# A change to a kernel

A Trainium2 kernel in raw Bass. Each change is traced through the code before it is run; then its result is given, and at the end why.

## The inputs

From the reference program:

~~~python
D_MODEL = 1024
BATCH = 1
SEQ = 1024
DEPTH = 1
DEC_BATCH = 8
DEC_SEQ = 1
PAST_LEN = 8192
PAGE_SIZE = 128
E_CONV = D_MODEL
E_POOL = D_MODEL
CONV_WIDTH = 31
CONV_BUF = CONV_WIDTH - 1
POOL_WINDOWS = (2, 4, 8, 16)
N_POOL_GROUPS = len(POOL_WINDOWS)
POOL_GROUP = E_POOL // N_POOL_GROUPS
POOL_BUF = max(POOL_WINDOWS) - 1
N_BRANCH = 2
D_IN = 3 * E_CONV + 2 * E_POOL + N_BRANCH * D_MODEL
RMS_EPS = 1e-6
LN_EPS = 1e-5
kernel_name = "conv_pool_gated_hybrid_step"
_drawn_inputs = setup_inputs
def setup_inputs(seed: int = 0) -> dict:
    key = jax.random.key(seed)
    ks = jax.random.split(key, 24)
    f32 = jnp.float32
    nrm = lambda k, s, sc: jax.random.normal(k, s, f32) * sc
    return {
        "x_prompt": nrm(ks[0], (BATCH, SEQ, D_MODEL), 1.0),
        "x_sample": nrm(ks[1], (DEC_BATCH, DEC_SEQ, D_MODEL), 1.0),
        "state_conv": nrm(ks[2], (DEPTH, DEC_BATCH, CONV_BUF, E_CONV), 1.0),
        "state_pool": nrm(ks[3], (DEPTH, DEC_BATCH, POOL_BUF, E_POOL), 1.0),
        "c_prompt": nrm(ks[4], (BATCH, D_MODEL), 1.0),
        "c_sample": nrm(ks[5], (DEC_BATCH, D_MODEL), 1.0),
        "w_ada": nrm(ks[6], (DEPTH, D_MODEL, 3 * D_MODEL), 0.5 * D_MODEL ** -0.5),
        "b_ada": nrm(ks[7], (DEPTH, 3 * D_MODEL), 0.01),
        "g_norm": 1.0 + nrm(ks[8], (DEPTH, D_MODEL), 0.02),
        "w_in": nrm(ks[9], (DEPTH, D_MODEL, D_IN), D_MODEL ** -0.5),
        "w_dw": nrm(ks[10], (DEPTH, CONV_WIDTH, E_CONV), CONV_WIDTH ** -0.5),
        "b_dw": nrm(ks[11], (DEPTH, E_CONV), 0.01),
        "ln_g": 1.0 + nrm(ks[12], (DEPTH, E_CONV), 0.02),
        "ln_b": nrm(ks[13], (DEPTH, E_CONV), 0.01),
        "w_a_out": nrm(ks[14], (DEPTH, E_CONV, D_MODEL), E_CONV ** -0.5),
        "w_grp": nrm(ks[15], (DEPTH, N_POOL_GROUPS, POOL_GROUP, POOL_GROUP), POOL_GROUP ** -0.5),
        "pool_scale": 1.0 + nrm(ks[16], (DEPTH, E_POOL), 0.1),
        "w_b_out": nrm(ks[17], (DEPTH, E_POOL, D_MODEL), E_POOL ** -0.5),
        "w_out": nrm(ks[18], (DEPTH, D_MODEL, D_MODEL), D_MODEL ** -0.5),
        "g_final": 1.0 + nrm(ks[19], (D_MODEL,), 0.02),
    }
def setup_inputs(seed=0):
    import zlib
    import numpy as np
    out = dict(_drawn_inputs(seed))
    spreads = {}
    factors = {'b_ada': 4.135,
     'g_norm': 2.839,
     'b_dw': 8.0,
     'ln_g': 8.0,
     'ln_b': 8.0,
     'pool_scale': 5.896,
     'g_final': 2.836}
    for name, (base, spread) in spreads.items():
        noise = np.random.default_rng([zlib.crc32(name.encode()), seed]).standard_normal(out[name].shape)
        drawn = base * np.exp(spread * noise) if base else spread * noise
        out[name] = __import__('jax').numpy.asarray(drawn.astype(out[name].dtype))
    for name, factor in factors.items():
        out[name] = (out[name] * factor).astype(out[name].dtype)
    return out
~~~

## The kernel

This version passes the check below. Parts that the changes do not touch are left out, as marked.

~~~python
from contextlib import ExitStack
import concourse.bass as bass
from concourse import mybir
F32 = mybir.dt.float32
F32R = mybir.dt.float32r
ACT = mybir.ActivationFunctionType
ALU = mybir.AluOpType
AX_X = mybir.AxisListType.X
P = 128
D = 1024
SEQ = 1024
NSAMP = 8
TOK = SEQ + NSAMP
CHUNKS = 3
CW = TOK // CHUNKS
KT = D // P
PAIRS = KT // 2
CONV_W = 31
CONV_BUF = CONV_W - 1
# ... lines 20 to 22 left out
NMOD = 1 + NSAMP
ADA_CHUNK = 512
ADA_BLOCKS = ADA_CHUNK // P
# ... lines 26 to 29 left out
TOKB = CW // TOKBS
# ... lines 31 to 37 left out
FIRST_JOBS = [("merge_a", 0), ("merge_a", 1), ("merge_b", 0), ("merge_b", 1)]
JOB_B = len(FIRST_JOBS)
# ... lines 40 to 42 left out
PAIR_ORDER = [
# ... lines 44 to 49 left out
N = len(PAIR_ORDER)
PAIR_OF = {pair: n for n, pair in enumerate(PAIR_ORDER)}
# ... lines 52 to 55 left out
STORED = {"conv_z": "silu_z", "merge_a": "sig_a", "merge_b": "sig_b"}
STORES = [n for n, (kind, _) in enumerate(PAIR_ORDER) if kind in STORED]
# ... lines 58 to 73 left out
ITEMS = item_table()
LAST = len(ITEMS)
AT = {item: q for q, item in enumerate(ITEMS)}
# ... lines 77 to 80 left out
    for q, (form, n) in enumerate(ITEMS):
# ... lines 82 to 95 left out
        slot = AT["P3", PAIR_OF["pool_in", g]] + 2
# ... lines 97 to 104 left out
POOL_OUT_AT = {(g, x): slot for slot, (g, x, step) in POOL_STEPS.items() if step == "out"}
POOL_HI_AT = {slot + 1: gx for gx, slot in POOL_OUT_AT.items()}
POOL_LO_AT = {slot + 3: gx for gx, slot in POOL_OUT_AT.items()}
# ... lines 108 to 113 stand in the diff
    for slot in range(LAST + 1):
        form, n = ITEMS[slot - 1] if slot else ("", 0)
        kind = PAIR_ORDER[n][0]
        if form in ("P5", "P3") or (kind == "glu_value" and form in ("P2", "P4")) or form == "MIX":
            clock = max(clock, late + slot * SLOT_COST)
            clock += COST["mix" if form == "MIX" else "half"]
            if kind == "glu_value" and form in ("P5", "P3"):
                clock += COST["half"]
        clock += COST["lo"]
        if slot in POOL_STEPS:
# ... lines 124 to 138 stand in the diff
            left[x] -= 1
            clock += cost
            last_x = x
# ... lines 142 to 144 left out
    while left[0] + left[1]:
        x = 1 - last_x if left[1 - last_x] else last_x
        rest.append((g, x))
        left[x] -= 1
        last_x = x
    return taps, rest
TAPS, REST_TAPS = tap_table()
# ... lines 152 to 157 stand in the diff
POOL_EXT_AT = {POOL_OUT_AT[g, 1] + 9: g for g in range(PAIRS)}
B_STORE_AT = {AT["MIX", n] + 9: gx for n, gx in MIX_IN.items()}
WARM_SUMS = 14
# ... lines 161 to 164 left out
WARM_FIRST = 4
WARM_FINAL = 6
SUMS_0_AT = 5
# ... lines 168 to 173 stand in the diff
    return 2 + s + 1 if s < JOB_B else s + 1
def raw_count(s):
    return 16 * (s // 2 + 1) if s < JOB_B else 16 * (s // 2)
def build(nc, t):
    with ExitStack() as ctx:
# ... lines 179 to 187 left out
        hf = at("hf", [2 * KT, TOK], F32, zone_h)
        gr = at("gr", [2 * KT, TOK], F32R, zone_g)
        gf = at("gf", [2 * KT, TOK], F32, zone_g)
        bf = at("bf", [KT, TOK], F32, zone_b)
# ... lines 192 to 203 left out
        conv_y = place("conv_y", [2, TOK], F32)
        conv_u = place("conv_u", [2, CONV_BUF + TOK], F32)
# ... lines 206 to 219 left out
        row_mean = place("row_mean", [TOK], F32)
        stage_lo = place("stage_lo", [2, TOK], F32)
# ... lines 222 to 227 left out
        par_all = place("par_all", [PAIRS, 2, N_PAR], F32)
# ... lines 229 to 236 left out
        mod = place("mod", [6, ADA_BLOCKS, NMOD], F32)
# ... lines 238 to 248 left out
        G_NORM, LN_G, LN_B, G_FINAL = range(4)
# ... lines 250 to 287 left out
        def sem(name):
            return ctx.enter_context(nc.semaphore(name))
# ... lines 290 to 300 left out
        b_loaded = [sem(f"b_loaded{i}") for i in range(3)]
        sigb_loaded = [sem(f"sigb_loaded{i}") for i in range(4)]
        y_loaded = [sem(f"y_loaded{i}") for i in range(4)]
# ... lines 304 to 306 left out
        stage_free = [sem(f"stage_free{i}") for i in range(4)]
        y_free = sem("y_free")
        conv_state_stored = sem("conv_state_stored")
        pool_state_stored = sem("pool_state_stored")
# ... lines 311 to 328 left out
        h_lo_done = sem("h_lo_done")
        h_full_done = sem("h_full_done")
# ... lines 331 to 339 left out
        pe_done = sem("pe_done")
# ... lines 341 to 345 left out
        item_done = sem("item_done")
# ... lines 347 to 349 left out
        c11_out = sem("c11_out")
        c12_out = sem("c12_out")
        c21_out = sem("c21_out")
        c22_out = sem("c22_out")
# ... lines 354 to 359 stand in the diff
        p_ready = sem("p_ready")
        p_hi_done = sem("p_hi_done")
        p_lo_done = sem("p_lo_done")
        y_summed = sem("y_summed")
        b_hi_done = sem("b_hi_done")
        b_lo_done = sem("b_lo_done")
# ... lines 366 to 389 left out
        dve_chain = sem("dve_chain")
        block = ctx.enter_context(nc.Block())
        @block.sync
        def _(sp):
            for n in range(4):
                sp.dma_start(bf[:, 2 * n:2 * n + 2, :], t["x_t"][:, 2 * n:2 * n + 2, :]).then_inc(x_loaded[n], 16)
# ... lines 396 to 404 left out
            sp.dma_start(par_all[:], t["par"]).then_inc(par_loaded, 16)
# ... lines 406 to 415 left out
            def store_y(g):
                for x in range(2):
                    sp.wait_ge(conv_done, 2 * g + x + 1)
                sp.dma_start(t["y_conv"][:, 2 * g:2 * g + 2], conv_y[:]).then_inc(y_free, 16)
            def state_moves(q):
                if q in CONV_STORE_AT:
                    g = CONV_STORE_AT[q]
                    sp.wait_ge(u_ready, 4 * g + 2)
                    sp.dma_start(t["conv_p"][:, 2 * g:2 * g + 2], conv_u[:, :, SEQ:SEQ + CONV_BUF]).then_inc(conv_state_stored, 16)
                    sp.dma_start(t["conv_s"][:, 2 * g:2 * g + 2], ext_conv[:, :, 1:CONV_W, :]).then_inc(conv_state_stored, 16)
# ... lines 426 to 430 left out
                if q in POOL_STORE_AT:
                    g = POOL_STORE_AT[q]
                    sp.wait_ge(u_ready, 4 * g + 4)
                    sp.dma_start(t["pool_p"][:, 2 * g:2 * g + 2], pool_u[:, :, 1 + SEQ:POOL_MAX + SEQ]).then_inc(pool_state_stored, 16)
# ... lines 435 to 440 left out
                if q in B_STORE_AT and B_STORE_AT[q][0] + 1 < PAIRS:
                    g, x = B_STORE_AT[q]
                    sp.wait_ge(mix_out, 2 * g + x + 1)
                    sp.dma_start(t["b"][:, 2 * g + x:2 * g + x + 1], stage_lo[:, x:x + 1, :]).then_inc(stage_free[x], 16)
# ... lines 445 to 447 left out
            for q in range(LAST):
# ... lines 449 to 462 left out
                elif form == "P4":
# ... lines 464 to 467 left out
            for q in range(LAST, LAST + 4):
                sp.wait_ge(item_lo, q - 3)
                s, half = (q - LAST) % 2, (q - LAST) // 2
# ... lines 471 to 500 stand in the diff
            load_main(JOB_B + 5)
            sp.wait_ge(y_sq_summed, KT - 1)
            sp.dma_start(hf[:, 0:KT, :], t["silu_z"]).then_inc(siluz_loaded, 16)
            for s in range(JOB_B + 6, JOB_A + 2):
                load_main(s)
            sp.wait_ge(pe_done, JOB_A)
            sp.dma_start(gf[:, KT:KT + 2, :], t["sig_a"][:, 0:2]).then_inc(siga_loaded[0], 16)
            sp.dma_start(gate_raw[:], t["w_ada"][4]).then_inc(gate_loaded, 16)
            load_main(JOB_A + 2)
            sp.dma_start(gf[:, KT + 2:2 * KT, :], t["sig_a"][:, 2:KT]).then_inc(siga_loaded[1], 16)
# ... lines 511 to 516 left out
            sp.wait_ge(pe_done, JOB_OUT)
            sp.dma_start(hf[:, 0:2, :], t["x_t"][:, 0:2]).then_inc(xres_loaded[0], 16)
            load_main(JOB_OUT + 3)
            sp.dma_start(hf[:, 2:KT, :], t["x_t"][:, 2:KT]).then_inc(xres_loaded[1], 16)
            for s in range(JOB_OUT + 4, JOBS):
                load_main(s)
            for n, (c, m0, m1) in enumerate(OUT_PARTS):
                sp.wait_ge(y_out_ready, n + 1)
                sp.dma_start(t["y"][:, m0:m1, cols(c)], hf[:, KT + m0:KT + m1, cols(c)]).then_inc(out_stored, 16)
            sp.wait_ge(out_stored, 16 * len(OUT_PARTS))
            sp.wait_ge(conv_state_stored, 32 * PAIRS)
            sp.wait_ge(pool_state_stored, 32 * PAIRS)
        @block.gpsimd
        def _(pool):
            nc.gpsimd.memset(c_act[:], 0.0).then_inc(c_padded, 1)
            nc.gpsimd.memset(ones[:], 1.0 / D)
# ... lines 533 to 538 stand in the diff
                    pool.wait_ge(item_done, AT["P1", 2 * c - 8] + 1)
                first = FIRST_PAIR_BLOCK + 4 * c
                tiles0, tiles1 = (t["w_main"][first + x:first + 4:2].rearrange("a p c -> p a c") for x in range(2))
# ... lines 542 to 547 left out
                pool.dma_start(s1, a22, accum_op=ALU.add).then_inc(sum_added, 16)
                pool.dma_start(s3, a11, accum_op=ALU.add).then_inc(sum_added, 16)
# ... lines 550 to 552 left out
                pool.dma_start(s2, a11, accum_op=ALU.add).then_inc(sum_added, 16)
                pool.wait_ge(sum_added, 64 * c + 48)
                pool.dma_start(s4, s2).then_inc(sum_copied, 16)
# ... lines 556 to 561 stand in the diff
                quad = slice(k % QUADS * QUAD, (k % QUADS + 1) * QUAD)
                return nc.tensor.matmul(bank[quad, :], c_act[:, k, :], w[:, k, :], start=(k < QUADS), stop=(k >= KT - QUADS),
                                        tile_position=(0, k % QUADS * QUAD))
            def modulation_turn(bank, rows):
                for j in range(ADA_BLOCKS):
                    last = nc.tensor.matmul(bank[:, j * NMOD:(j + 1) * NMOD], rows[:, j * P:(j + 1) * P], pick[:], start=True, stop=True)
# ... lines 568 to 681 left out
            def t_product(q, bank, form, start=False):
# ... lines 683 to 685 left out
                block_product(q, bank, tr[:, j, 0], tr[:, j, 1], start=start).then_inc(item_done, 1)
            for q in range(LAST):
                form, n = ITEMS[q]
                pe.wait_ge(item_lo, q + 1)
                if form == "P1":
# ... lines 691 to 694 left out
                    else:
                        pe.wait_ge(c21_out, n - 1)
                    if n - 1 in MIX_IN:
                        pe.wait_ge(mix_out, sum(m < n for m in MIX_IN))
                    block_product(q, bank_a(n), hr[:, 0:KH, HALVES[0]], hr[:, KT:KT + KH, HALVES[0]], start=True).then_inc(item_done, 1)
# ... lines 700 to 708 left out
                if form == "P2":
                    pe.wait_ge(seeded, n + 1)
                    block_product(q, bank_b, hr[:, KH:KT, HALVES[0]], hr[:, KT + KH:2 * KT, HALVES[0]]).then_inc(item_done, 1)
# ... lines 712 to 717 left out
                if form == "P3":
                    pe.wait_ge(c22_out, n + 1)
                    block_product(q, bank_c, hr[:, KH:KT, HALVES[1]], hr[:, KT + KH:2 * KT, HALVES[1]]).then_inc(item_done, 1)
                if form == "MIX":
                    g, x = MIX_IN[n]
                    pe.wait_ge(p_lo_done, 2 * g + 2)
                    pe.wait_ge(c21_out, n)
                    pe.wait_ge(c12_out, n)
                    block_product(q, bank_a(n - 1), pool_p[:, 0:2, HALVES[0]], pool_p[:, 2:4, HALVES[0]], n_k=2, start=True)
                    block_product(q, bank_c, pool_p[:, 0:2, HALVES[1]], pool_p[:, 2:4, HALVES[1]], n_k=2, start=True).then_inc(item_done, 1)
            def job(s_par, hi, lo, after_k=None, before_k=None):
                for k in range(KT):
                    if before_k:
                        before_k(k)
                    last = k_step(s_par, k, slice(k * P, (k + 1) * P), hi[k], lo[k], KT)
# ... lines 733 to 740 stand in the diff
                    token_sums(aux[:, 0, 0:CW], row_mean[:, cols(2)], mean_done)
            def var_sums(k):
                if k == 2:
# ... lines 744 to 750 left out
            def job_pairs(first, count, hi, lo):
                for s in range(first, first + count):
                    pe.wait_ge(w_lo_done, lo_count(s))
                    pe.wait_ge(dve_evac, s - 1 - JOB_B)
                    job(s % 2, hi, lo)
            def b_step(s, k):
                return k_step(s % 2, k, slice(k * P, (k + 1) * P), b_hi[k], b_lo[k], KT)
            pe.wait_ge(c11_out, N)
            pe.wait_ge(c21_out, N)
            pe.wait_ge(item_lo, LAST + 2)
            for k in range(KH):
                pe.wait_ge(b_lo_done, k + 1)
                for s in range(JOB_B, JOB_B + 2):
# ... lines 764 to 770 stand in the diff
                for k in range(KH, KT):
                    pe.wait_ge(b_lo_done, k + 1)
                    last = b_step(s, k)
                    if s == JOB_B:
                        mean_third(k)
                last.then_inc(pe_done, 1)
            for s in range(JOB_B + 2, JOB_B + 4):
                pe.wait_ge(w_lo_done, lo_count(s))
                pe.wait_ge(dve_evac, s - 1 - JOB_B)
                job(s % 2, b_hi, b_lo, after_k=var_sums if s == JOB_B + 3 else None)
            job_pairs(JOB_B + 4, 4, b_hi, b_lo)
            a_hi = [br[:, k, :] for k in range(KT)]
            a_lo = [hr[:, k, :] for k in range(KT)]
            def single(s, hi, lo, before_k=None):
                pe.wait_ge(w_lo_done, lo_count(s))
                pe.wait_ge(dve_evac, s - 1 - JOB_B)
# ... lines 787 to 799 left out
            gate_turn(0)
            gate_chunk(1)
            single(JOB_A + 4, a_hi, a_lo)
# ... lines 803 to 809 stand in the diff
            def token_columns(c, rows):
                for b in range(TOKBS):
                    for n, row in enumerate(rows):
                        t0 = c * CW + b * TOKB
                        last = nc.tensor.matmul(aux[0:TOKB, c % 2, b:b + 1], row[:, t0:t0 + TOKB], ones[:, 0:1],
                                                start=(n == 0), stop=(n == len(rows) - 1))
# ... lines 816 to 823 left out
            def last_product(c, s, after_k={}):
                if c == 0:
                    pe.wait_ge(w_lo_done, lo_count(s))
                    pe.wait_ge(dve_evac, s - 1 - JOB_B)
# ... lines 828 to 831 left out
                last.then_inc(pe_done, 1)
# ... lines 833 to 852 left out
        def _(act):
            def split_hi(slot, n, loaded):
                act.wait_ge(raw_full[slot], loaded)
                nc.scalar.activation(w_hi[:, slot, 0:n], w_raw[:, slot, 0:n], ACT.Copy).then_inc(w_hi_done, 1)
# ... lines 857 to 863 left out
            def ada_out(q):
# ... lines 865 to 867 left out
                nc.scalar.activation(ada_rows[:, q % 2, :], ada_bank[q], ACT.Copy).then_inc(ada_rows_ready, 1)
            def h_hi(e):
                q, j = e // 2, e % 2
                act.wait_ge(h_scaled, e + 1)
                nc.scalar.activation(hr[:, e, 0:SEQ], bf[:, e, 0:SEQ], ACT.Identity, bias=mod[:, q, j, 0:1]).then_inc(h_hi_done, 1)
# ... lines 873 to 878 stand in the diff
                nc.scalar.activation(w_hi[:, s, n], w_raw[:, s, n], ACT.Copy).then_inc(w_hi_done, 1)
            for e in range(KT):
                act.wait_ge(x_loaded[e // 2], 16)
                nc.scalar.activation(hf[:, e, :], bf[:, e, :], ACT.Square).then_inc(x_squared, 1)
            first_split(0, 0)
            act.wait_ge(x_var_done, 1)
            nc.scalar.activation(x_rstd, x_sums, ACT.Sqrt, bias=eps[:, 0:1]).then_inc(x_std_ready, 1)
# ... lines 886 to 889 left out
            for g in range(2):
                act.wait_ge(x_spread, g + 1)
                nc.scalar.activation(row_rstd[:, g * QCOLS:(g + 1) * QCOLS], rstd_bank[g], ACT.Copy).then_inc(rstd_copied, 1)
            ada_out(0)
            for e in range(KT):
                h_hi(e)
                if e % 2 == 1 and e // 2 + 1 < 4:
                    ada_out(e // 2 + 1)
# ... lines 898 to 906 stand in the diff
            def store_first(s):
                kind, x = FIRST_JOBS[s]
                act.wait_ge(act_evac, s + 1)
                act.dma_start(t[STORED[kind]][:, x:x + 1], stage[s].rearrange("p (a t) -> p a t", a=1)).then_inc(stage_free[s], 16)
            def item_split(q):
                n = item_columns(q)
                if q < 2:
                    act.wait_ge(pe_done, 3)
                elif q < 6:
                    act.wait_ge(pe_done, 4)
                elif q < LAST:
                    act.wait_ge(item_done, q - 3)
                else:
                    act.wait_ge(item_done, AT["MIX", max(MIX_IN)] + 1)
# ... lines 921 to 928 stand in the diff
                nc.scalar.activation(tr[:, T_OF[form], 0], tf[:, T_OF[form], 1], ACT.Copy).then_inc(t_hi_done, 1)
            evac_first(2)
# ... lines 931 to 937 left out
            FUNC = {"glu_gate": ACT.Sigmoid, "merge_a": ACT.Sigmoid, "merge_b": ACT.Sigmoid, "pool_z": ACT.Silu, "conv_z": ACT.Silu,
                    "pool_in": ACT.Copy}
            def row_free(n, x):
# ... lines 941 to 943 left out
                if kind == "pool_z":
                    act.wait_ge(stage_free[x], 16 * (1 + g))
                if kind in STORED:
                    act.wait_ge(stage_free[2 + x], 16 * (1 + STORES.index(n)))
# ... lines 948 to 955 left out
            def store_tile(n, x):
                kind, g = PAIR_ORDER[n]
                act.wait_ge(act_out, ACT_OUT["C12" if x == 0 else "C21", n])
                act.dma_start(t[STORED[kind]][:, 2 * g + x:2 * g + x + 1], stage_hi[:, x:x + 1, :]).then_inc(stage_free[2 + x], 16)
# ... lines 960 to 969 stand in the diff
                act.wait_ge(item_done, slot)
                if form == "P1":
                    if n:
                        act.wait_ge(c11_out, n)
                    nc.scalar.activation(bank_b, bank_a(n), ACT.Copy).then_inc(seeded, 1)
                if form == "P6":
                    if n:
                        act.wait_ge(c12_out, n)
                    nc.scalar.activation(halves(u2[:]), bank_a(n), ACT.Copy).then_inc(u2_ready, 1)
                if form == "P7":
                    if n:
                        act.wait_ge(c22_out, n)
                    nc.scalar.activation(halves(u3[:]), bank_a(n), ACT.Copy).then_inc(u3_ready, 1)
                if form == "P2" and kind != "glu_value":
# ... lines 984 to 986 left out
                    act.sem_inc(c11_out, 1)
                if form == "P4" and kind != "glu_value":
                    row_free(n, 1)
                    nc.scalar.activation(halves(row_of(n, 1)[:, HALVES[0]]), bank_a(n), FUNC[kind], scale=-1.0).then_inc(act_out, 1)
                    act.wait_ge(act_out, ACT_OUT["C21", n])
                    act.sem_inc(c21_out, 1)
                before, n_before = ITEMS[slot - 2] if slot > 1 else ("", 0)
                if PAIR_ORDER[n_before][0] not in ("glu_value", "pool_in"):
                    if before == "P5":
                        c22_function(n_before)
                    if before == "P3":
                        c12_function(n_before)
                if 3 <= slot and slot + 3 < LAST + 4:
                    item_split(slot + 3)
                if before == "P3" and PAIR_ORDER[n_before][0] in STORED:
                    store_tile(n_before, 0)
                if form == "P4" and kind in STORED:
                    store_tile(n, 1)
                if slot in POOL_HI_AT:
# ... lines 1006 to 1013 stand in the diff
            for e in range(2, KT):
                b_split_hi(e)
            def split_for(s):
                if s + 2 < JOBS:
                    act.wait_ge(pe_done, s + 1)
                    split_hi(s % 2, KT * P, raw_count(s + 2))
            for c in range(CHUNKS):
# ... lines 1021 to 1031 stand in the diff
                nc.scalar.activation(row_rstd[:, cols(c)], aux[:, c % 2, 0:CW], ACT.Sqrt, bias=eps[:, 1:2]).then_inc(y_std_ready, 1)
            def silu_y(e):
                act.wait_ge(y_normed, e + 1)
                nc.scalar.activation(bf[:, e, :], bf[:, e, :], ACT.Silu, bias=vecs[:, LN_B, e:e + 1],
                                     scale=vecs[:, LN_G, e:e + 1]).then_inc(y_silu, 1)
            silu_y(0)
            silu_y(1)
            split_for(JOB_B + 3)
            for e in range(KT):
                act.wait_ge(a_full, e + 1)
                nc.scalar.activation(br[:, e, :], full_a, ACT.Copy).then_inc(a_hi_done, 1)
# ... lines 1043 to 1047 left out
            for m in range(KT):
                if m in (3, 4):
                    n = m - 3
                    act.wait_ge(gate_done, n + 1)
                    nc.scalar.activation(gate_rows[:], aux[:, n, :], ACT.Copy).then_inc(gate_rows_ready, 1)
                split_for(JOB_A + m)
                act.wait_ge(m_full, m + 1)
                nc.scalar.activation(gr[:, m, :], hf[:, KT + m, :], ACT.Copy).then_inc(m_hi_done, 1)
            def final_square(n, m, t0, t1):
                row = hf[:, KT + m, t0:t1]
                act.wait_ge(x_new_ready, n + 1)
                nc.scalar.activation(bf[:, m, t0:t1], row, ACT.Square).then_inc(x_new_squared, 1)
                act.wait_ge(x_new_squared, n + 1)
                nc.scalar.activation(row, row, ACT.Copy, scale=vecs[:, G_FINAL, m:m + 1]).then_inc(x_new_scaled, 1)
# ... lines 1062 to 1064 left out
            for c in range(CHUNKS):
# ... lines 1066 to 1068 left out
                if c == 0:
                    nc.scalar.activation(row_rstd[:, cols(c)], aux[:, 0, 0:CW], ACT.Sqrt, bias=eps[:, 0:1]).then_inc(f_std_ready, 1)
                else:
                    nc.scalar.activation(tok_rstd[0:TOKB, c * TOKBS:(c + 1) * TOKBS], aux[0:TOKB, c % 2, 0:TOKBS], ACT.Sqrt,
                                         bias=eps[0:TOKB, 0:1]).then_inc(f_std_ready, 1)
        @block.vector
        def _(dve):
            v = nc.vector
            links = [0]
            def link(ins):
                links[0] += 1
                ins.then_inc(dve_chain, 1)
                dve.wait_ge(dve_chain, links[0])
            def split_lo(slot, n, count):
                dve.wait_ge(w_hi_done, count)
                v.tensor_tensor(w_lo[:, slot, 0:n], w_raw[:, slot, 0:n], w_hi[:, slot, 0:n].bitcast(F32), ALU.subtract).then_inc(w_lo_done, 1)
# ... lines 1085 to 1178 left out
            def results(slot):
# ... lines 1180 to 1208 left out
                if form == "P2" and kind == "glu_value":
# ... lines 1210 to 1212 left out
                    v.tensor_tensor(halves(row_of(n, 0)[:, first]), bank_b, halves(sig[:, 0, first]), ALU.mult).then_inc(c11_out, 1)
                if form == "P4" and kind == "glu_value":
                    dve.wait_ge(item_done, slot)
                    dve.wait_ge(act_out, ACT_OUT["C21", n - 1])
                    v.scalar_tensor_tensor(out=halves(row_of(n, 1)[:, first]), in0=bank_a(n), scalar=-1.0, in1=halves(sig[:, 1, first]),
                                           op0=ALU.mult, op1=ALU.mult).then_inc(c21_out, 1)
                if form == "MIX":
                    g, x = MIX_IN[n]
                    z = PAIR_OF["pool_z", g]
                    dve.wait_ge(item_done, slot)
# ... lines 1223 to 1229 left out
                    dve.sem_inc(mix_out, 1)
            def pool_step(g, x, step):
# ... lines 1232 to 1242 left out
                full = sig[:, x, :]
# ... lines 1244 to 1251 left out
                v.tensor_tensor(full[:, 0:POOL_MAX], full[:, 0:POOL_MAX], u[:, POOL_MAX:2 * POOL_MAX], ALU.subtract)
                v.tensor_tensor(full[:, SEQ:TOK], full[:, SEQ:TOK], u[:, POOL_MAX + SEQ:POOL_MAX + TOK], ALU.subtract).then_inc(p_ready, 1)
            def pool_lo(g, x):
                dve.wait_ge(p_hi_done, g * 2 + (x + 1))
                v.tensor_tensor(pool_p[:, 2 + x, :], sig[:, x, :], pool_p[:, x, :].bitcast(F32), ALU.subtract).then_inc(p_lo_done, 1)
            tap_no = [0, 0]
            tap_link = [0, 0]
            def conv_samples(g, x):
                ys = conv_y[:, x, SEQ:TOK]
                link(v.tensor_tensor(prod[:], ext_conv[:, x, :, :], wide(par_all[:, g, x, 0:CONV_W], NSAMP), ALU.mult))
                link(v.tensor_reduce(ys, prod[:].rearrange("p k s -> p s k"), AX_X, ALU.add))
# ... lines 1263 to 1292 stand in the diff
                if slot:
                    results(slot)
                item_lo_part(slot + 2)
# ... lines 1296 to 1299 left out
                for g, x in TAPS[slot]:
                    tap(g, x)
                if slot >= LAST - 1:
# ... lines 1303 to 1310 left out
            def split_for(s):
                if s + 2 < JOBS:
                    split_lo(s % 2, KT * P, lo_count(s + 2))
            def merge_b(m):
                s = JOB_B + m
                dve.wait_ge(pe_done, s + 1)
                dve.wait_ge(sigb_loaded[m // 2], 16)
                row = hf[:, KT + m, :]
                v.tensor_tensor(by_chunk(row), ps_job(s), by_chunk(row), ALU.mult).then_inc(dve_evac, 1)
            dve.wait_ge(mean_ready, CHUNKS)
# ... lines 1321 to 1336 stand in the diff
                dve.wait_ge(y_std_ready, c + 1)
                link(v.reciprocal(row_rstd[:, cols(c)], row_rstd[:, cols(c)]))
            for e in range(KT):
                if e == 3:
                    merge_b(3)
                    split_for(JOB_B + 3)
                last = v.tensor_tensor(bf[:, e, :], bf[:, e, :], row_rstd, ALU.mult)
# ... lines 1344 to 1346 left out
            for e in range(KT):
                dve.wait_ge(y_silu, e + 1)
                v.tensor_tensor(full_a, bf[:, e, :], hf[:, e, :], ALU.mult).then_inc(a_full, 1)
# ... lines 1350 to 1354 left out
                dve.sem_inc(a_lo_done, 1)
            merge_b(7)
            split_for(JOB_B + 7)
            for m in range(KT):
                s = JOB_A + m
                dve.wait_ge(pe_done, s + 1)
                dve.wait_ge(siga_loaded[min(m // 2, 1)], 16)
                t_row, m_row = gf[:, KT + m, :], hf[:, KT + m, :]
                v.tensor_tensor(by_chunk(t_row), ps_job(s), by_chunk(t_row), ALU.mult).then_inc(dve_evac, 1)
                dve.wait_ge(dve_evac, s + 1 - JOB_B)
                v.tensor_tensor(m_row, t_row, m_row, ALU.add).then_inc(m_full, 1)
                split_for(s)
                dve.wait_ge(m_hi_done, m + 1)
                v.tensor_tensor(gr[:, KT + m, :], m_row, gr[:, m, :].bitcast(F32), ALU.subtract).then_inc(m_lo_done, 1)
                if m in (4, 5):
                    n = m - 4
                    dve.wait_ge(gate_turned, n + 1)
                    v.tensor_tensor(mod[:, 4 + n, :, :], aux[:, n, 0:ADA_BLOCKS * NMOD].rearrange("p (j n) -> p j n", j=ADA_BLOCKS),
                                    wide(ada_b[:, 4 + n, :], NMOD), ALU.add).then_inc(gate_ready, 1)
# ... lines 1374 to 1385 left out
            for m in range(KT - 2):
                dve.wait_ge(pe_done, JOB_OUT + m + 1)
# ... lines 1388 to 1399 left out
            def last_sum(c, tiles):
                for m in tiles:
                    dve.wait_ge(x_new_squared, 2 * c + m + 1)
                    ins = v.tensor_tensor(sq_sum[:, cols(c)], sq_sum[:, cols(c)], bf[:, m, cols(c)], ALU.add)
# ... lines 1404 to 1411 left out
            def norm(rstd):
                c, m0, m1 = next(parts)
                dve.wait_ge(x_new_scaled, KT + 2 * c)
                rows = hf[:, KT + m0:KT + m1, cols(c)]
# ... lines 1416 to 1438 left out
def kernel(**inputs):
# ... lines 1440 to 1493 left out
    def rows(x):
# ... lines 1495 to 1499 left out
~~~

## The check

Each version is built for the chip and then run in the instruction-level simulator with its race detector on. The run must end, and the outputs must be finite and agree with the reference within bounds. A version can fail by a data race, a semaphore race, a deadlock, NaN or inf, wrong values, a read of memory that it has not written, or a refusal by the build. The simulator fills memory that was never written with NaN and refuses most reads of bytes that still belong to an earlier tile.

## Change 1, to the kernel above

~~~diff
--- before.py
+++ after.py
@@ -108,6 +108,7 @@
 SLOT_COST = 2745
 LAG = 1500
 COST = {"lo": 580, "half": 680, "tap": 1165, "first_tap": 1900, "last_tap": 2270, "level": 1130, "out": 2100, "pool_lo": 1150, "mix": 1370}
+GV_AT = {form: [AT[form, PAIR_OF["glu_value", g]] for g in range(PAIRS)] for form in ("P3", "P4")}
 def tap_table():
     taps = {slot: [] for slot in range(LAST + 1)}
     clock, late, left, g, last_x = 0, 0, {0: 0, 1: 0}, -1, 1
@@ -124,15 +125,15 @@
             clock += COST["out" if POOL_STEPS[slot][2] == "out" else "level"]
         if slot in POOL_LO_AT:
             clock += COST["pool_lo"]
-        if (form, kind) == ("P3", "glu_value"):
+        if slot - 2 in GV_AT["P3"]:
             g += 1
-            left[0] = CONV_W
-        if (form, kind) == ("P4", "glu_value"):
-            left[1] = CONV_W
+            left[0] = CONV_W - 1
+        if slot - 2 in GV_AT["P4"]:
+            left[1] = CONV_W - 1
         due = g + 1 < PAIRS and slot == AT["P5", PAIR_OF["glu_value", g + 1]]
         while left[0] + left[1]:
             x = 1 - last_x if left[1 - last_x] else last_x
-            cost = COST["first_tap" if left[x] == CONV_W else "last_tap" if left[x] == 1 else "tap"]
+            cost = COST["first_tap" if left[x] == CONV_W - 1 else "last_tap" if left[x] == 1 and g == PAIRS - 1 else "tap"]
             if not due and clock + cost > late + (slot + 1) * SLOT_COST + LAG:
                 break
             taps[slot].append((g, x))
@@ -152,6 +153,8 @@
 Y_STORE_AT = {max(slot for slot in TAPS if (g, 0) in TAPS[slot] or (g, 1) in TAPS[slot]) + 7: g for g in range(PAIRS - 1)}
 def later(form, kind, slots):
     return {AT[form, PAIR_OF[kind, g]] + slots: g for g in range(PAIRS)}
+MEAN_AFTER = {9: 0, 12: 1}
+TAP0_AT = {AT[form, PAIR_OF["glu_value", g]] + 2: (g, x) for g in range(PAIRS) for x, form in enumerate(("P3", "P4"))}
 CONV_STORE_AT = later("P3", "glu_value", 9)
 CONV_EXT_AT = later("P4", "glu_value", 14)
 POOL_STORE_AT = later("P3", "pool_in", 10)
@@ -168,6 +171,8 @@
 SUMS_1_AT = 6
 SPREAD_AT = 3
 OUT_PARTS = [(0, 0, 4), (0, 4, KT), (1, 0, 4), (1, 4, KT), (2, 0, 2), (2, 2, 4), (2, 4, 6), (2, 6, KT)]
+B_HI = [0, 1, 2, 3, 8, 9, 10, 11]
+B_LO = [4, 5, 6, 7, 12, 13, 14, 15]
 N_PAR = CONV_W + 2
 N_POOLC = DOUBLINGS + 1 + 2 * POOL_MAX
 def lo_count(s):
@@ -354,6 +359,8 @@
         act_out = sem("act_out")
         mix_out = sem("mix_out")
         samples_done = sem("samples_done")
+        tap0_done = sem("tap0_done")
+        mean_added = sem("mean_added")
         dve_evac = sem("dve_evac")
         u_ready = sem("u_ready")
         conv_done = sem("conv_done")
@@ -471,30 +478,33 @@
                 sp.dma_start(raw4[:, q % 4, :], t["w_main"][MAIN_B + s][:, (lower, upper)[half]]).then_inc(raw_loaded[q % 4], 16)
             for x in range(2):
                 sp.wait_ge(stage_free[x], 16 * PAIRS)
-            sp.wait_ge(item_done, AT["P5", N - 1] + 1)
-            sp.dma_start(gf[:, KT:KT + 2, :], t["b"][:, 0:2]).then_inc(b_loaded[0], 16)
-            sp.dma_start(gf[:, KT + 2:KT + 4, :], t["b"][:, 2:4]).then_inc(b_loaded[1], 16)
+            sp.wait_ge(item_done, AT["P7", N - 1] + 1)
+            sp.dma_start(gf[:, B_LO[0]:B_LO[1] + 1, :], t["b"][:, 0:2]).then_inc(b_loaded[0], 16)
+            sp.dma_start(gf[:, B_LO[2]:B_LO[3] + 1, :], t["b"][:, 2:4]).then_inc(b_loaded[1], 16)
             sp.wait_ge(item_done, AT["P4", N - 1] + 1)
-            sp.dma_start(gf[:, KT + 4:KT + 6, :], t["b"][:, 4:6]).then_inc(b_loaded[2], 16)
+            sp.dma_start(gf[:, B_LO[4]:B_LO[5] + 1, :], t["b"][:, 4:6]).then_inc(b_loaded[2], 16)
             def load_main(s):
                 if s < JOB_B + 4:
                     sp.wait_ge(item_lo, LAST + 4)
                 else:
                     sp.wait_ge(w_lo_done, lo_count(s - 2))
                 sp.dma_start(w_raw[:, s % 2, :], t["w_main"][MAIN_B + s - JOB_B]).then_inc(raw_full[s % 2], 16)
+            sp.wait_ge(item_done, LAST)
             load_main(JOB_B + 2)
             load_main(JOB_B + 3)
+            for k in range(2, 4):
+                sp.wait_ge(stage_free[k], 16 * (1 + len(STORES)))
+            sp.dma_start(hf[:, KT:KT + 2, :], t["sig_b"][:, 0:2]).then_inc(sigb_loaded[0], 16)
             store_y(PAIRS - 1)
             sp.wait_ge(c12_out, N)
             sp.wait_ge(conv_state_stored, 32 * PAIRS)
             sp.wait_ge(pool_state_stored, 32 * PAIRS)
-            sp.wait_ge(y_free, 16 * PAIRS)
             for n in range(4):
-                sp.dma_start(bf[:, 2 * n:2 * n + 2, :], t["y_conv"][:, 2 * n:2 * n + 2]).then_inc(y_loaded[n], 16)
-            sp.wait_ge(item_done, LAST)
-            for k in range(2, 4):
-                sp.wait_ge(stage_free[k], 16 * (1 + len(STORES)))
-            for n in range(4):
+                if n == 3:
+                    sp.wait_ge(y_free, 16 * PAIRS)
+                rows = slice(2 * n, 2 * n + 2)
+                sp.dma_start(bf[:, rows, :], t["y_conv"][:, rows]).then_inc(y_loaded[n], 16)
+            for n in range(1, 4):
                 rows = slice(2 * n, 2 * n + 2)
                 sp.dma_start(hf[:, KT + 2 * n:KT + 2 * n + 2, :], t["sig_b"][:, rows]).then_inc(sigb_loaded[n], 16)
             load_main(JOB_B + 4)
@@ -533,6 +543,12 @@
             nc.gpsimd.memset(eps[:, 0:1], RMS_EPS)
             nc.gpsimd.memset(row_mean[:], 0.0)
             nc.gpsimd.memset(eps[:, 1:2], LN_EPS).then_inc(ones_ready, 1)
+            def add_rows(g):
+                pool.wait_ge(y_free, 16 * (g + 1))
+                for x in range(2):
+                    if g or x:
+                        pool.wait_ge(mean_added, 32 * g + 16 * x)
+                    pool.dma_start(row_mean[:], t["y_conv"][:, 2 * g + x, :], accum_op=ALU.add).then_inc(mean_added, 16)
             pool.wait_ge(ada_loaded[3][1], 16)
             for c in range(N // 2):
                 if c >= 4:
@@ -556,6 +572,9 @@
                 pool.wait_ge(sum_copied, 64 * c + 64)
                 pool.dma_start(s4, a12, accum_op=ALU.add).then_inc(sum_added, 16)
                 pool.wait_ge(sum_added, 64 * c + 64)
+                if c in MEAN_AFTER:
+                    add_rows(MEAN_AFTER[c])
+            add_rows(PAIRS - 2)
         @block.tensor
         def _(pe):
             def modulation_product(bank, k, w):
@@ -733,8 +752,8 @@
                     if after_k:
                         after_k(k)
                 last.then_inc(pe_done, 1)
-            b_hi = [gr[:, k, :] for k in range(KT)]
-            b_lo = [gr[:, KT + k, :] for k in range(KT)]
+            b_hi = [gr[:, k, :] for k in B_HI]
+            b_lo = [gr[:, k, :] for k in B_LO]
             def mean_third(k):
                 if k == KH:
                     pe.wait_ge(mean_ready, 1)
@@ -764,7 +783,7 @@
                     b_step(s, k)
             pe.wait_ge(item_lo, LAST + 4)
             pe.wait_ge(c12_out, N)
-            pe.wait_ge(y_summed, 2 * PAIRS)
+            pe.wait_ge(y_summed, 2)
             for c in range(2):
                 token_sums(aux[:, c, 0:CW], row_mean[:, cols(c)], mean_done)
             for s in range(JOB_B, JOB_B + 2):
@@ -803,7 +822,7 @@
             gate_turn(1)
             single(JOB_A + 5, a_hi, a_lo)
             job_pairs(JOB_A + 6, 2, a_hi, a_lo)
-            m_hi, m_lo = b_hi, b_lo
+            m_hi, m_lo = [gr[:, k, :] for k in range(KT)], [gr[:, KT + k, :] for k in range(KT)]
             single(JOB_OUT, m_hi, m_lo, before_k=lambda k: pe.wait_ge(m_lo_done, k + 1))
             job_pairs(JOB_OUT + 1, 4, m_hi, m_lo)
             single(JOB_OUT + 5, m_hi, m_lo)
@@ -873,6 +892,9 @@
                 if j == 0:
                     act.wait_ge(h_samples_ready, q + 1)
                     nc.scalar.activation(hr[:, e:e + 2, SEQ:TOK], bf[:, e:e + 2, SEQ:TOK], ACT.Copy).then_inc(h_samples_hi, 1)
+            def h_full(e):
+                act.wait_ge(h_lo_done, e + 1)
+                nc.scalar.activation(bf[:, e, 0:SEQ], bf[:, e, 0:SEQ], ACT.Identity, bias=mod[:, e // 2, e % 2, 0:1]).then_inc(h_full_done, 1)
             def first_split(s, half):
                 n = slice(half * KT * P // 2, (half + 1) * KT * P // 2)
                 act.wait_ge((raw_full if half else first_half_loaded)[s], 16)
@@ -898,9 +920,11 @@
                 if e == 1:
                     first_split(0, 1)
                     first_split(1, 1)
-            for e in range(KT):
-                act.wait_ge(h_lo_done, e + 1)
-                nc.scalar.activation(bf[:, e, 0:SEQ], bf[:, e, 0:SEQ], ACT.Identity, bias=mod[:, e // 2, e % 2, 0:1]).then_inc(h_full_done, 1)
+                if e % 2 == 1 and e > 1:
+                    h_full(e - 3)
+                    h_full(e - 2)
+            h_full(KT - 2)
+            h_full(KT - 1)
             def evac_first(s):
                 act.wait_ge(pe_done, s + 1)
                 nc.scalar.activation(by_chunk(stage[s]), ps_job(s), ACT.Sigmoid).then_inc(act_evac, 1)
@@ -921,8 +945,9 @@
                 act.wait_ge(raw_loaded[q % 4], 16 * (q // 4 + 1))
                 nc.scalar.activation(ring(q)[0][:, 0:n], raw4[:, q % 4, 0:n], ACT.Copy).then_inc(item_hi, 1)
             for s in range(2):
+                act.wait_ge(pe_done, s + 1)
+                split_hi(s, KT * P, raw_count(s + 2))
                 evac_first(s)
-                split_hi(s, KT * P, raw_count(s + 2))
                 store_first(s)
             for form in ("P6", "P7", "P5", "P4"):
                 act.wait_ge(t_summed, 3 if form == "P6" else 4)
@@ -960,10 +985,10 @@
             def b_split_hi(e):
                 if e < 6:
                     act.wait_ge(b_loaded[e // 2], 16)
-                    nc.scalar.activation(gr[:, e, :], gf[:, KT + e, :], ACT.Copy).then_inc(b_hi_done, 1)
+                    nc.scalar.activation(gr[:, B_HI[e], :], gf[:, B_LO[e], :], ACT.Copy).then_inc(b_hi_done, 1)
                 else:
                     act.wait_ge(mix_out, 2 * PAIRS)
-                    nc.scalar.activation(gr[:, e, :], stage_lo[:, e - 6, :], ACT.Copy).then_inc(b_hi_done, 1)
+                    nc.scalar.activation(gr[:, B_HI[e], :], stage_lo[:, e - 6, :], ACT.Copy).then_inc(b_hi_done, 1)
             for slot in range(1, LAST + 1):
                 form, n = ITEMS[slot - 1]
                 kind = PAIR_ORDER[n][0]
@@ -1006,8 +1031,17 @@
                     g, x = POOL_HI_AT[slot]
                     act.wait_ge(p_ready, 2 * g + x + 1)
                     nc.scalar.activation(pool_p[:, x, :], sig[:, x, :], ACT.Copy).then_inc(p_hi_done, 1)
+                if slot in TAP0_AT:
+                    g, x = TAP0_AT[slot]
+                    act.wait_ge(u_ready, 4 * g + 2)
+                    act.wait_ge(c11_out if x == 0 else c21_out, PAIR_OF["glu_value", g] + 1)
+                    if g:
+                        act.wait_ge(y_free, 16 * g)
+                    nc.scalar.activation(conv_y[:, x, 0:SEQ], conv_u[:, x, 0:SEQ], ACT.Identity, bias=par_all[:, g, x, CONV_W:CONV_W + 1],
+                                         scale=par_all[:, g, x, 0:1]).then_inc(tap0_done, 1)
+                if slot == LAST - 2:
+                    b_split_hi(0)
                 if slot == LAST - 1:
-                    b_split_hi(0)
                     b_split_hi(1)
             c12_function(N - 1)
             store_tile(N - 1, 0)
@@ -1021,11 +1055,12 @@
                 act.wait_ge(mean_done, c + 1)
                 nc.scalar.activation(row_mean[:, cols(c)], aux[:, c % 2, 0:CW], ACT.Copy).then_inc(mean_ready, 1)
             for e in range(KT):
-                if e == 4:
+                if e == 2:
                     split_for(JOB_B)
+                if e == 5:
+                    split_for(JOB_B + 1)
                 act.wait_ge(y_centred, e + 1)
                 nc.scalar.activation(hf[:, e, :], bf[:, e, :], ACT.Square).then_inc(y_squared, 1)
-            split_for(JOB_B + 1)
             split_for(JOB_B + 2)
             for c in range(CHUNKS):
                 act.wait_ge(y_var_done, c + 1)
@@ -1263,30 +1298,33 @@
                 link(v.tensor_scalar(ys, ys, par_all[:, g, x, CONV_W:CONV_W + 1], None, ALU.add))
                 dve.sem_inc(samples_done, 1)
             def tap(g, x):
-                k = tap_no[x] % CONV_W
+                k = 1 + tap_no[x] % (CONV_W - 1)
                 y = conv_y[:, x, 0:SEQ]
-                if k == 0:
+                if k == 1:
+                    dve.wait_ge(tap0_done, 2 * g + x + 1)
                     if g:
                         dve.wait_ge(y_free, 16 * g)
                     conv_samples(g, x)
-                    ins = v.tensor_scalar(y, conv_u[:, x, 0:SEQ], par_all[:, g, x, 0:1], par_all[:, g, x, CONV_W:CONV_W + 1], ALU.mult, ALU.add)
                 else:
                     dve.wait_ge(dve_chain, tap_link[x])
-                    ins = v.scalar_tensor_tensor(out=y, in0=conv_u[:, x, k:k + SEQ], scalar=par_all[:, g, x, k:k + 1], in1=y,
-                                                 op0=ALU.mult, op1=ALU.add)
+                ins = v.scalar_tensor_tensor(out=y, in0=conv_u[:, x, k:k + SEQ], scalar=par_all[:, g, x, k:k + 1], in1=y,
+                                             op0=ALU.mult, op1=ALU.add)
                 ins.then_inc(dve_chain, 1)
                 links[0] += 1
                 tap_link[x] = links[0]
                 tap_no[x] += 1
                 if k == CONV_W - 1:
                     dve.wait_ge(dve_chain, tap_link[x])
-                    link(v.tensor_tensor(row_mean[:], row_mean[:], conv_y[:, x, :], ALU.add))
-                    dve.sem_inc(y_summed, 1)
                     dve.sem_inc(conv_done, 1)
+                    if g == PAIRS - 1:
+                        if x == 0:
+                            dve.wait_ge(mean_added, 32 * (PAIRS - 1))
+                        link(v.tensor_tensor(row_mean[:], row_mean[:], conv_y[:, x, :], ALU.add))
+                        dve.sem_inc(y_summed, 1)
             def b_split_lo(e):
                 dve.wait_ge(b_hi_done, e + 1)
-                full = gf[:, KT + e, :] if e < 6 else stage_lo[:, e - 6, :]
-                v.tensor_tensor(gr[:, KT + e, :], full, gr[:, e, :].bitcast(F32), ALU.subtract).then_inc(b_lo_done, 1)
+                full = gf[:, B_LO[e], :] if e < 6 else stage_lo[:, e - 6, :]
+                v.tensor_tensor(gr[:, B_LO[e], :], full, gr[:, B_HI[e], :].bitcast(F32), ALU.subtract).then_inc(b_lo_done, 1)
             item_lo_part(0)
             item_lo_part(1)
             for slot in range(LAST + 1):
@@ -1321,16 +1359,16 @@
             for e in range(KT):
                 dve.wait_ge(y_loaded[e // 2], 16)
                 v.tensor_tensor(bf[:, e, :], bf[:, e, :], row_mean[:], ALU.subtract).then_inc(y_centred, 1)
-                if e == 5:
+                if e == 1:
                     merge_b(0)
                     split_for(JOB_B)
+                if e == 5:
+                    merge_b(1)
+                    split_for(JOB_B + 1)
             for e in range(1, KT):
                 dve.wait_ge(y_squared, e + 1)
                 v.tensor_tensor(sq_sum, hf[:, 0, :] if e == 1 else sq_sum, hf[:, e, :], ALU.add).then_inc(y_sq_summed, 1)
                 dve.wait_ge(y_sq_summed, e)
-                if e == 4:
-                    merge_b(1)
-                    split_for(JOB_B + 1)
             merge_b(2)
             split_for(JOB_B + 2)
             for c in range(CHUNKS):
~~~

### Trace

1. Hunks in order.
- Tables: `GV_AT`; taps open at `slot - 2`, with 30 taps per row instead of 31.
- `MEAN_AFTER`, `TAP0_AT`, `B_HI`, `B_LO`; semaphores `tap0_done`, `mean_added`.
- Sync: b loads move to `gf` rows 4..7 after P7 and 12, 13 after P4; the `sig_b` 0:2 load moves up; the `y_free` wait moves to n = 3.
- Pool: `add_rows` accumulates `y_conv` from DRAM into `row_mean`.
- Tensor: `b_hi`/`b_lo` through the new tables; `y_summed` wait becomes 2; `m_hi`/`m_lo` spelled out.
- Scalar: `h_full` interleaved with `h_hi`; split before `evac_first`; tap 0 written to `conv_y`; `b_split_hi(0)` one slot earlier; `split_for` calls moved.
- Vector: `tap` starts at k = 1; `row_mean` add only for the last g; `b_split_lo` rows; `merge_b` 0 and 1 moved.

2. Tap count. `k = 1 + tap_no[x] % (CONV_W - 1)` gives 1..30, with 30 entries per (g, x) in the table. Trip 0 has k = 1, trip 29 has k = 30 = `CONV_W - 1`, trip 30 has k = 1 for the next g. Tap 0 with the bias is the ACT `Identity` with `scale=par_all[:, g, x, 0:1]` and `bias=par_all[:, g, x, CONV_W:CONV_W + 1]`, which the Trainium skill gives as func(scale * in + bias). The sum is complete.

3. Does `tap0_done` count in the order in which it is waited? The table raises g at P3, so glu_value's P3 must precede its P4, or the old taps would have used the wrong g. Thus (g,0) gives 2g+1 and (g,1) gives 2g+2, all on ACT in program order. First values are 1 and 2, last 7 and 8. DVE waits exactly `2 * g + x + 1`.

4. Is `conv_u` complete when ACT reads it? High halves: `u_ready` 4g+2. Low halves: `c11_out` or `c21_out` at the pair's count, incremented by DVE's multiplies. The 30 leading columns and the `par_all` load are not waited for directly by ACT. DVE's tap code has no `par_loaded` wait, so DVE must take it earlier, in left-out lines; ACT then inherits it if it precedes the `u_ready` increment. The same holds for whoever clears the columns. Those lines decide and are not printed, so a small doubt stays here.

5. Can ACT overwrite `conv_y` too soon? For g > 0 it waits `y_free` 16g, raised by the store of g-1, itself behind `conv_done` for both rows. DVE's mean reads of `conv_y` for g < 3 are gone. `conv_u` being rewritten for g+1 comes on DVE after the taps of g, the first of which waited for tap 0. Both orders hold.

6. Does ACT's `y_free` wait hang? Taps of g-1 are drained at the latest at slot P5 of glu_value g, so its store is at most at P5+7. If the raw loads use the printed tail's `item_lo, q - 3`, sync needs `item_lo` P5+4 there, which DVE reaches at slot P5+1. ACT's split for it comes at or before slot P5+1, while ACT stops only at P3+2, later than P5. DVE already waited for the same count one slot earlier before the change, so no cycle is seen.

7. `row_mean`. Pool's memset precedes `ones_ready`; the first `add_rows` waits `y_free` 16, which follows work that began with `ones_ready`. The Trainium skill warns that an accumulating DMA must wait for the earlier one's semaphore: the waits are none, 16, 32, 48, 64, 80, one per DMA, ending at 96. DVE's `mean_added, 32 * (PAIRS - 1)` is 96. It stands only at x = 0; could x = 1 finish first? `last_x` starts at 1, so x = 0 goes first, never lags, and x = 1 ends each g with `last_x` = 1 again. So x = 0 finishes first for g = 3, and its wait covers both. `y_summed` reaches 2, as PE waits.

8. Does `add_rows(0)` after c = 9 hold up needed sums? The 56 column tiles less four first jobs make N = 26, so c runs 0..12 and both keys exist. c = 9 already waits for P1 of pair 10, and sums c = 10 serve pairs 20 and 21. Only the store of g = 0 must come before those, which the spread of four glu_value groups leaves room for. After c = 12 nothing follows on Pool except the additions.

9. Rows of `gr`. A T operand, hi plus lo, is 2 x 4 x 516 elements, four rows of 1032, so four fill the 16 rows. The old loads used rows 8..11 after P5 and 12, 13 after P4, which fits P6, P7, P5, P4 at 0, 4, 8, 12. New: rows 4..7 after P7, 12 and 13 after P4. Hi e = 0, 1 go to rows 0, 1 (P6), e = 4..7 to rows 8..11 after the loop. `b_split_lo` works in place on the loaded row after `b_hi_done`. `m_hi`/`m_lo` are restored as 0..7 and 8..15, and `sig_a` still waits `pe_done` JOB_A.

10. `b_split_hi(0)` at slot LAST-2 waits `b_loaded[0]`. Sync first needs `item_lo` LAST, done in DVE slot LAST-3 from ACT's split in slot LAST-4, and then P7's item. Neither needs ACT beyond that point. This closes.

11. Sync tail. `y_conv` rows of g < 3 load without a direct `y_free` wait, but `store_y(3)` waits `conv_done` and DVE waited `y_free` 48 before those taps. n = 3 waits 64. `sig_b` 0:2 lands in `hf` KT, KT+1 after `item_done` LAST and both stage waits.

12. Moved splits. ACT squares e = 0, 1, then splits JOB_B; DVE centres e = 0, 1, then merges 0 and splits. ACT splits JOB_B+1 before needing `y_centred` 6; DVE gives 6, then merges 1. Of the `sig_b` loads, `merge_b(0)` and `merge_b(1)` need only `sigb_loaded[0]`, already issued. No crossed wait. Splitting ahead of `evac_first` takes its own `pe_done` wait.

13. `h_full`: at e = 3 ACT waits `h_lo_done` 1 and 2, before `ada_out(3)`. This hangs if DVE scales all rows before its first lo; that order lies in lines left out. The lag of two rows fits a loop interleaved by pair of rows, but it is not proved.

14. Weighing: no printed line yields a fault. The riskiest new access is ACT's write of `conv_y`, closed by `act.wait_ge(y_free, 16 * g)` and DVE's `tap0_done` wait. Residual risks are the DVE order around `h_lo` and ACT's inherited view of `par_all`. The forecast is a pass.

Verdict before the run: it passes the check (chance of passing: 75 in 100).

### Result

The version failed with a data race.

~~~text
RaceCondition: Single-core race (core 0)
WRITE(bf_53) without proper synchronization with prior op READ(conv_y_58) which is DVE instruction #701, but this WRITE is only synchronized with DVE instructions through #700. The current op is SDMA packets on HWDGE queue of SP (qSPDynamicHW) engines 0,1,2,3,4,5,6,7,8,9,10,11,12,13,14,15 (#254 on engine 0).
Prior Instruction I-11471 : DVE TensorTensor out=[dt.float32@row_mean_70_set:[[1032, 128], [1, 1032]]] in=[dt.float32@row_mean_70_set:[[1032, 128], [1, 1032]], dt.float32@conv_y_58_set+1032:[[2064, 128], [1, 1032]]] op=AluOpType.add  update:S[dve_chain]++1
Current Instruction I-695 :  SP DMACopy wait:S[pool_state_stored]>=128 out=[dt.float32@bf_53_set:[[8256, 128], [1, 2064]]] in=[dt.float32@y_conv_set:[[8256, 128], [1, 2064]]] queue=qSPDynamicHW mode=Copy oob_is_err=True cce_op=AluOpType.bypass single_packet=False ant_dge_precooked=True  update:S[y_loaded0]+=16
~~~

## Trying a fix

The current instruction is SP's load I-695 of `y_conv` rows 0, 1 into `bf`; the prior one is DVE's add I-11471, #701, which reads `conv_y[:, 1, :]`. The two tiles share bytes. SP is ordered only through #700. Before the change, DVE added to `row_mean`, waited through `link`, and only then raised `conv_done`; `store_y(3)` waiting for 8 therefore covered the add. The moved line `dve.sem_inc(conv_done, 1)` now comes first, so neither `store_y` nor anything after it covers the last add. Step 11 took `conv_done` as enough. SP must see that add finished before overwriting `conv_y`. Waiting for `y_summed` 2 ahead of the loads supplies this and leaves the early store; swapping DVE's lines would hold the store back too.

~~~diff
--- before.py
+++ after.py
@@ -498,4 +498,5 @@
             store_y(PAIRS - 1)
             sp.wait_ge(c12_out, N)
+            sp.wait_ge(y_summed, 2)
             sp.wait_ge(conv_state_stored, 32 * PAIRS)
             sp.wait_ge(pool_state_stored, 32 * PAIRS)
~~~

`y_summed` reaches 2 only after `link` has waited for the second add, so all four loads follow both reads. The wait closes no cycle: DVE's adds need Pool's 96, which rests on stores of g below 3, already issued. The main risk is `store_y(3)` reading `conv_y` while loads 0 to 2 write `bf` without its `y_free`; equal shapes should put each partition on one ring, where a later write follows an earlier read. Later moved merges may still hide something. Chance of passing: 80 in 100.

The patched version passed the check.

The run confirms the fix: the wait on `y_summed` cures the race in the simulator; the patched version was not run on a chip. It puts the `y_conv` loads, and all that sync issues after them, behind the last sums; the early store and the later `y_free` wait stay. That the stores Pool needs were already issued rested on left-out lines. The other moved hunks passed together, none tested alone.

## Why change 1 failed

The message gives the rule: a DMA write must be ordered after an engine's earlier read of the same memory, whatever tensor names the two use. Before the change, `conv_done` rose after the linked add, so it also meant that the sum had read `conv_y`.

A chip could be harmed: by the Trainium skill's page "Trainium Architecture — The Big Picture" the engines run in parallel and synchronise only through semaphores. No wait held the load back until the add was done, so the load could replace `conv_y` under the sum.

The trace in hindsight. Step 11 stopped short. It let the `y_conv` loads pass because `store_y(3)` waits `conv_done` and an earlier `y_free` 48 was inherited. That checks the DRAM source rows only; it never asks who still reads the memory under the destination `bf`. What it says of the source rows holds: DVE waits `y_free` 48 before the taps that raise `conv_done` to 7 and 8.

Step 7 handled the very add and checked its counts, but not its new place after `dve.sem_inc(conv_done, 1)`. Step 5 noted that the reads for g < 3 are gone and did not follow the one for g = 3. Step 1 did not list the swap at all.

The diff prints both orders. That `bf` reuses working memory could be suspected from sync's waits on `c12_out`, `conv_state_stored` and `pool_state_stored` before loads whose data need none of them. The `y_free` wait moved to n = 3 looks like a suspect but is not the cause: it follows a store released by the same early `conv_done`, so it would not have ordered the add.

Step 14's claim that no printed line yields a fault falls with this. Its verdict on ACT's write of `conv_y` stands: the message does not name that write, and the patched version leaves it as it is.

To carry over. When an edit moves a semaphore increment ahead of a read or a write on the same engine, list every waiter on that semaphore and ask whether a later conflicting access to the same bytes, under any tensor name, relied on that read or write being done and has no other order after it.
